# A change to a kernel

A Trainium2 kernel in raw Bass. Each change is traced through the code before it is run; then its result is given, and at the end why.

## The inputs

From the reference program:

~~~python
D_MODEL = 2048
BATCH = 1
SEQ = 512
DEPTH = 1
CHUNK = 64
D_MIX = D_MODEL
SB_HEADS = 8
SB_HEAD_DIM = 128
SB_WIDTH = SB_HEADS * SB_HEAD_DIM
SB_BLOCK = 128
SG_GROUPS = 8
SG_WIDTH = D_MIX - SB_WIDTH
SG_GROUP_DIM = SG_WIDTH // SG_GROUPS
SG_BLOCK = 128
IN_WIDTH = 3 * SB_WIDTH + 2 * SG_WIDTH
PEER_HEADS = 8
PEER_N_KEYS = 128
PEER_N_EXPERTS = PEER_N_KEYS * PEER_N_KEYS
PEER_KEY_DIM = 128
PEER_TOPK = 16
PEER_TOKEN_BLOCK = 128
RMS_EPS = 1e-6
kernel_name = 'hybrid_stickbreak_gmlp_peer'
_drawn_inputs = setup_inputs
def setup_inputs(seed: int = 0) -> dict:
    key = jax.random.key(seed)
    ks = jax.random.split(key, 16)
    f32 = jnp.float32
    nrm = lambda k, shape, scale: jax.random.normal(k, shape, f32) * scale
    gain = lambda k, shape: 1.0 + 0.02 * jax.random.normal(k, shape, f32)
    return {
        'x': jax.random.normal(ks[0], (BATCH, SEQ, D_MODEL), f32),
        'norm_mix': gain(ks[1], (DEPTH, D_MODEL)),
        'w_in': nrm(ks[2], (DEPTH, D_MODEL, IN_WIDTH), D_MODEL ** -0.5),
        'q_norm': gain(ks[3], (DEPTH, SB_HEAD_DIM)),
        'k_norm': gain(ks[4], (DEPTH, SB_HEAD_DIM)),
        'sg_norm': gain(ks[5], (DEPTH, SG_GROUPS, SG_GROUP_DIM)),
        'sg_w': nrm(ks[6], (DEPTH, SG_GROUPS, SG_BLOCK, SG_BLOCK), SG_BLOCK ** -0.5),
        'sg_b': 1.0 + 0.1 * jax.random.normal(ks[7], (DEPTH, SG_GROUPS, SG_BLOCK), f32),
        'out_norm_sb': gain(ks[8], (DEPTH, SB_WIDTH)),
        'out_norm_sg': gain(ks[9], (DEPTH, SG_WIDTH)),
        'w_out': nrm(ks[10], (DEPTH, D_MIX, D_MODEL), D_MIX ** -0.5),
        'norm_ffn': gain(ks[11], (DEPTH, D_MODEL)),
        'peer_w_query': nrm(ks[12], (DEPTH, D_MODEL, PEER_HEADS * 2 * PEER_KEY_DIM), D_MODEL ** -0.5),
        'peer_sub_keys': nrm(ks[13], (DEPTH, 2, PEER_N_KEYS, PEER_KEY_DIM), PEER_KEY_DIM ** -0.5),
        'peer_u': nrm(ks[14], (DEPTH, PEER_N_EXPERTS, D_MODEL), D_MODEL ** -0.5),
        'peer_v': nrm(ks[15], (DEPTH, PEER_N_EXPERTS, D_MODEL), PEER_HEADS ** -0.5),
    }
def setup_inputs(seed=0):
    import zlib
    import numpy as np
    out = dict(_drawn_inputs(seed))
    spreads = {}
    factors = {'q_norm': 5.451,
     'k_norm': 5.368,
     'sg_norm': 4.2,
     'out_norm_sb': 3.449,
     'out_norm_sg': 3.451,
     'norm_ffn': 3.034}
    for name, (base, spread) in spreads.items():
        noise = np.random.default_rng([zlib.crc32(name.encode()), seed]).standard_normal(out[name].shape)
        drawn = base * np.exp(spread * noise) if base else spread * noise
        out[name] = __import__('jax').numpy.asarray(drawn.astype(out[name].dtype))
    for name, factor in factors.items():
        out[name] = (out[name] * factor).astype(out[name].dtype)
    return out
~~~

## The kernel

This version passes the check below. Parts that the changes do not touch are left out, as marked.

~~~python
from contextlib import ExitStack
import concourse.bass as bass
from concourse import mybir
ALU = mybir.AluOpType
ACT = mybir.ActivationFunctionType
AX_X = mybir.AxisListType.X
F32 = mybir.dt.float32
F32R = mybir.dt.float32r
U32 = mybir.dt.uint32
P = 128
SEQ = 512
D = 2048
KD = D // P
HEADS = 8
HD = 128
WIDTH = HEADS * HD
NBANK = 8
BANK = 512
EPS = 1e-6
BIG = 1.0e30
PH = 8
# ... lines 22 to 29 left out
NB = SEQ - P
TB = NB // P
# ... lines 32 to 40 left out
Q_PART, K_PART, V_PART, G_PART, U_PART = range(5)
IN_A, IN_B0, OUT_A, IN_B1, QUERY_A, IN_B2, OUT_B, QUERY_B, AHEAD = 0, 40, 44, 60, 62, 78, 112, 128, 144
# ... lines 43 to 60 left out
    if AHEAD <= n < DOWN:
        return (n - AHEAD - HOT_FIRST) % len(HOT_BATCH) < 2
    if n < BOTH:
        return False
    if n < LAST:
        return (n - BOTH) % 2 == 0 or (n - BOTH) // 2 % 2 == 0
    return (n - LAST) % 2 == 0
ROWS = [("u", s) for s in range(P)] + [("v", s) for s in range(P)] + [("out", 0), ("h", 0)] + \
# ... lines 69 to 75 stand in the diff
N_HOT = NEAR // 4
HOT_RING = 3
HOT_BATCH = (4, 4, 4, 4, 0, 0)
HOT_ROWS = (1, 0, 1, 0, 2, 2)
HOT_AT = [0] * PRE
for _i in range(len(HOT_BATCH) * BATCHES):
    HOT_AT[HOT_FIRST + _i] = HOT_BATCH[_i % len(HOT_BATCH)]
HOT_END = HOT_FIRST + len(HOT_BATCH) * BATCHES
# ... lines 84 to 90 stand in the diff
        for r in range(len(RETRIEVE_ROWS)):
            ROWS_AT[AHEAD + AHEAD_TILE * t + 2 + 2 * r] = 1
    for i in range(HOT_FIRST, HOT_END):
        ROWS_AT[AHEAD + i] = HOT_ROWS[(i - HOT_FIRST) % len(HOT_ROWS)]
    for i in range(HOT_END, PRE):
        ROWS_AT[AHEAD + i] = 2 if i < PRE - 2 else 1
    for n in range(DOWN, BOTH):
        ROWS_AT[n] = 2 if n % 10 == 0 else 1
    left, spots = N_ROWS - sum(ROWS_AT), range(BOTH, LAST)
    for j, n in enumerate(spots):
        ROWS_AT[n] = left * (j + 1) // len(spots) - left * j // len(spots)
    assert sum(ROWS_AT) == N_ROWS and min(ROWS_AT) >= 0
fill_rows()
ROW_POS = [n for n in range(N_PIECES) for _ in range(ROWS_AT[n])]
def row_buffers():
    bufs, prev, last = [], [], {}
    for r in range(N_ROWS):
        have = [0, 1] + ([2] if ROW_POS[r] >= OUT_B else []) + ([3] if r >= P else [])
# ... lines 109 to 111 left out
        last[b] = r
    return bufs, prev
ROW_BUF, ROW_PREV = row_buffers()
ROW_FULL = [sum(32 if ROWS[q][0] == "h" else 16 for q in range(r + 1) if ROW_BUF[q] == ROW_BUF[r])
# ... lines 116 to 120 left out
(IN_NORM_A, IN_NORM_B, MIX_NORM_A, FFN_NORM_A, MIX_NORM_B, FFN_NORM_B) = range(6)
def layer(nc, x, nm, nf, ny, qn, kn, sgn, sgw, sgb, keys, w_in, w_out, w_q, pu, u_rows, pv, v_rows, nf_row, out):
# ... lines 123 to 158 left out
    projB = [at(f"projB_{p}", [P, TB, WIDTH], F32, 96 + 12 * p) for p in range(5)]
    qk_n = at("qk_n", [P, 2, 2, TB, HD], F32, 48)
    qkT = at("qkT", [P, 2, 2, NB], F32, 54)
    sp_t = at("sp_t", [P, 2, 1152], F32, 60)
    sp = at("sp", [P, 2, 1152], F32, 69)
    w_att = at("w_att", [P, 2, 1152], F32, 78)
    sgwB = at("sgwB", [P, HEADS, P], F32, 87)
    sgnB = at("sgnB", [P, WIDTH], F32, 91)
    x1B = at("x1B", [P, TB, D], F32, 108)
    junkB = at("junkB", [P, WIDTH], F32, 140)
# ... lines 169 to 200 left out
    ident = at("ident", [P, P], F32, 192)
    tri = at("tri", [P, P], F32, 192.5)
    neg1 = at("neg1", [P, P], F32, 193)
    keep = at("keep", [P, P], F32, 193.5)
    block_m = at("block_m", [P, P], F32, 194)
# ... lines 206 to 227 left out
    qgain, kgain, sgb_s = part(1), part(1), part(8)
    ss = part(48)
    ss_part = part(16)
# ... lines 231 to 236 left out
    statB = part(72).rearrange("p (s t h) -> p s t h", s=3, t=TB)
    def ss_of(stage, n):
        return ss[:, 8 * stage:8 * stage + n]
    with ExitStack() as ctx:
        ps = ctx.enter_context(nc.psum_tensor("ps", [P, NBANK, BANK], F32))
# ... lines 242 to 244 left out
        s_xa, s_xb, s_sgp = sem("x_a_loaded"), sem("x_b_loaded"), sem("gmlp_loaded")
# ... lines 246 to 250 left out
        row_sq = [sem(f"row_squares_{s}") for s in range(6)]
# ... lines 252 to 256 left out
        in_out_a, in_out_b, sq_made = sem("in_a_copied"), sem("in_b_copied"), sem("head_squares")
        st_var, st_root, st_inv = sem("stats_var"), sem("stats_root"), sem("stats_inv")
# ... lines 259 to 261 left out
        s_sgm, vb_a, mix_a, gated_a = sem("gmlp_a_masked"), sem("vb_a"), sem("mix_a"), sem("gated_a")
# ... lines 263 to 270 left out
        vb_made, mixed, gated = sem("vb_made"), sem("mixed"), sem("gated")
        qk_normed, qk_turned, qkT_out = sem("qk_normed"), sem("qk_turned"), sem("qkT_out")
        z_done, z_step, z_ln = sem("z_done"), sem("z_step"), sem("z_ln")
        sp_made, sp_kept = sem("sp_made"), sem("sp_kept")
        tails, z_blocked, w_made = sem("tails"), sem("z_blocked"), sem("w_made")
        pv_done, y_out = sem("pv_done"), sem("y_out")
# ... lines 277 to 284 left out
        act_made, ahi_made, alo_made = sem("act_made"), sem("a_hi_made"), sem("a_lo_made")
        d_made, y_added = sem("down_done"), sem("expert_y_added")
        gathered = [sem(f"gathered_{b}") for b in range(4)]
        row_used, far_gelu, far_weight = sem("row_used"), sem("far_gelu"), sem("far_weight")
        in_psum = sem("gelu_in_psum")
        s_out0, acc_copied, fold_made, folded, fin, s_stored = (sem("out_a_stored"), sem("acc_copied"), sem("fold_made"),
                                                               sem("folded"), sem("out_added"), sem("out_stored"))
        s_xend, fin_turned = sem("x_end_loaded"), sem("fin_turned")
# ... lines 293 to 298 stand in the diff
            return ap.broadcast_to(shape)
        acc = ps[:, 4:8, :].rearrange("p b n -> p (b n)")
        TURN_BANKS = {IN_NORM_A: (2, 3, 4, 5), MIX_NORM_A: (5, 6, 7, 0), FFN_NORM_A: (2, 3, 4, 0),
                      IN_NORM_B: (2, 3, 4, 5), MIX_NORM_B: (0, 1, 2, 3), FFN_NORM_B: (0, 1, 2, 3)}
        GAIN_OF = {IN_NORM_A: 0, IN_NORM_B: 0, MIX_NORM_A: 1, MIX_NORM_B: 1, FFN_NORM_A: 2, FFN_NORM_B: 2}
        SQ_A = {0: 4, 1: 8, 2: 12, 3: 16, 6: 20, 7: 24}
        SQ_B = {0: 36, 1: 48, 2: 60, 3: 72, 6: 84, 7: 96}
        SP_A, SP_B = {Q_PART: 0, K_PART: 1, G_PART: 2}, {Q_PART: 0, K_PART: 1, G_PART: 2}
        ZB = {0: ((0, 0, TB * P),), 1: ((512, 0, TB * P),), 2: ((896, P, P), (1024, 2 * P, P)),
              3: ((384, 2 * P, P),)}
        def z_col(b, t):
            if b == 0:
                return (t - 1) * P
            if b == 1:
                return 512 + (t - 1) * P
            if b == 2:
                return 896 + (t - 2) * P
            return 384
        @block.sync
        def _(sp_eng):
            cursor = [0]
            def load_upto(last):
                while cursor[0] <= min(last, N_PIECES - 1):
# ... lines 322 to 327 left out
                    elif n < OUT_A:
# ... lines 329 to 355 left out
            sp_eng.dma_start(sgwA[:], sgw).then_inc(s_sgp, 16)
            sp_eng.dma_start(sgnA[:], sgn).then_inc(s_sgp, 16)
# ... lines 358 to 366 left out
            sp_eng.dma_start(sgwB[:], sgw).then_inc(s_sgp, 16)
            sp_eng.dma_start(sgnB[:], sgn).then_inc(s_sgp, 16)
            sp_eng.wait_ge(pv_done, HEADS)
            sp_eng.wait_ge(qk_normed, 2 * HEADS)
# ... lines 371 to 517 left out
        def _(act):
# ... lines 519 to 533 left out
            def turn_hi_b(stage, first, end):
                for k in range(first, end):
                    act.wait_ge(turned[stage], k + 1)
                    act.activation(bT_hi[:, k, :], ps[:, TURN_BANKS[stage][k % 4], 0:NB], ACT.Copy,
                                   scale=gains[:, GAIN_OF[stage], k:k + 1]).then_inc(t_hi[stage], 1)
            squares = [0]
            def square_head(src, dst, n):
# ... lines 541 to 543 left out
                act.activation(sq[:].rearrange("p a n -> p (a n)")[:, j * HD:(j + 1) * HD], src, ACT.Square,
                               accum_out=dst).then_inc(sq_made, 1)
# ... lines 546 to 589 left out
            for i in range(10):
# ... lines 591 to 593 left out
                if i == 1:
                    act.wait_ge(s_xb, 16)
                    act.wait_ge(row_sq[IN_NORM_A], 1)
                    for t in range(TB):
                        act.activation(junk_in[:], x0B[:, t, :], ACT.Square, accum_out=ss_of(IN_NORM_B, 3)[:, t:t + 1])\
                           .then_inc(row_sq[IN_NORM_B], 1)
                        act.wait_ge(row_sq[IN_NORM_B], t + 1)
                    root(IN_NORM_B, TB)
                elif i == 3:
                    act.wait_ge(st_var, 1)
                    act.activation(statA[:, 0:2, :], statA[:, 0:2, :], ACT.Sqrt).then_inc(st_root, 1)
# ... lines 605 to 611 left out
                elif i == 6:
                    zA = ps[:, 2:4, :].rearrange("p b (h n) -> p (b h) n", h=4)
                    act.wait_ge(z_a, 1)
                    act.activation(sptA[:], zA, ACT.Abs).then_inc(z_a_ln, 1)
                    act.wait_ge(z_a_ln, 1)
                    act.activation(sptA[:], sptA[:], ACT.Exp, scale=-1.0).then_inc(z_a_ln, 1)
                    act.wait_ge(z_a_ln, 2)
                    act.activation(sptA[:], sptA[:], ACT.Ln, bias=1.0).then_inc(z_a_ln, 1)
                elif i == 7:
                    act.wait_ge(st_var, 2)
                    act.activation(statA[:, 2, :], statA[:, 2, :], ACT.Sqrt).then_inc(st_root, 1)
                    act.wait_ge(zb_a, 1)
                    act.activation(sptA[:], zA, ACT.Exp).then_inc(w_a, 1)
                elif i == 8:
                    act.wait_ge(pv_a, 1)
                    act.activation(qA[:], ps[:, 5:7, :].rearrange("p b n -> p (b n)"), ACT.Copy).then_inc(y_a, 1)
                    act.wait_ge(y_a, 1)
                    act.activation(junkA[:], qA[:], ACT.Square, accum_out=ss_of(MIX_NORM_A, 2)[:, 0:1])\
                       .then_inc(row_sq[MIX_NORM_A], 1)
# ... lines 631 to 637 left out
            act.wait_ge(row_sq[MIX_NORM_A], 1)
            act.activation(junkA[:], uA[:], ACT.Square, accum_out=ss_of(MIX_NORM_A, 2)[:, 1:2])\
               .then_inc(row_sq[MIX_NORM_A], 1)
# ... lines 641 to 644 left out
            for c in range(4):
                hi_upto(OUT_A + 4 * c + 5)
                act.wait_ge(o_a, c + 1)
                act.wait_ge(row_sq[MIX_NORM_A], 2)
                if c >= 2:
                    act.wait_ge(row_sq[FFN_NORM_A], c - 1)
                act.activation(junkA[:, (c % 2) * BANK:(c % 2 + 1) * BANK], xA[:, c * BANK:(c + 1) * BANK], ACT.Square,
                               accum_out=ss_part[:, c:c + 1]).then_inc(row_sq[FFN_NORM_A], 1)
# ... lines 653 to 656 left out
            def copy_q_turned(c):
# ... lines 658 to 660 left out
                act.activation(qcA[:, c % 2, :], ps[:, 3, :], ACT.Copy).then_inc(qaT_out, 1)
            def copy_score_a(c):
                act.wait_ge(sa_done, c + 1)
                act.activation(scoreA[:, 4 * c:4 * c + 4, :].rearrange("p a n -> p (a n)"), ps[:, SA_BANK[c], :],
                               ACT.Copy).then_inc(sa_out, 1)
            act.wait_ge(mix_a, HEADS)
            for c in range(4):
# ... lines 668 to 674 left out
                if c == 0:
                    act.wait_ge(row_sq[FFN_NORM_A], 4)
                else:
                    act.wait_ge(qa_turned, c)
                act.activation(qrA[:, c % 2, :], ps[:, 1 + c % 2, :], ACT.Copy).then_inc(qa_out, 1)
                for h in range(2):
                    if c >= 2:
                        act.wait_ge(qa_sq, 2 * c + h - 3)
                    act.activation(junkQ[:, 2 * (c % 2) + h, :], ps[:, 1 + c % 2, 256 * h:256 * h + 256], ACT.Square,
                                   accum_out=rqA[:, 2 * c + h:2 * c + h + 1]).then_inc(qa_sq, 1)
            hi_upto(80)
            copy_q_turned(3)
            hi_upto(81)
            copy_score_a(3)
            act.wait_ge(rq_var, 1)
            act.activation(rqA, rqA, ACT.Sqrt).then_inc(rq_root, 1)
            for c in range(1, 10):
                hi_upto(in_b(c, 3) + 2)
                evac_b(c)
# ... lines 694 to 750 stand in the diff
                act.activation(junkB[:, 256 * t:256 * t + 256], projB[Q_PART][:, t, 768:WIDTH], ACT.Square,
                               accum_out=ss_part[:, TB + t:TB + t + 1]).then_inc(row_sq[MIX_NORM_B], 1)
            root(MIX_NORM_B, 2 * TB)
            turn_hi_b(MIX_NORM_B, 0, KD)
            far_next = [0]
            FAR_GELUS = []
            for kind, z, a, count in (("u", z_far, a_far, P), ("u2", z2, a2, G2)):
                for first in range(0, count, U_BATCH):
                    FAR_GELUS.append((ROWS.index((kind, first + U_BATCH - 1)), z[:, first:first + U_BATCH],
                                      a[:, first:first + U_BATCH]))
# ... lines 761 to 766 left out
            act.sem_inc(row_sq[FFN_NORM_B], 2)
            for c in range(4):
                hi_upto(OUT_B + 4 * c + 5)
                for t in range(TB):
                    m = 3 * c + t
                    act.wait_ge(o_b, m + 1)
                    act.wait_ge(row_sq[FFN_NORM_B], m + 1)
                    act.activation(junkB[:, (m % 2) * BANK:(m % 2 + 1) * BANK], x1B[:, t, c * BANK:(c + 1) * BANK],
                                   ACT.Square, accum_out=ss_part[:, 4 * t + c:4 * t + c + 1])\
                       .then_inc(row_sq[FFN_NORM_B], 1)
                far_gelus(OUT_B + 4 * c)
            root(FFN_NORM_B, TB)
            turn_hi_b(FFN_NORM_B, 0, KD)
            def copy_score_b(c):
# ... lines 781 to 783 left out
                for t in range(TB):
                    act.activation(scoreB[t][:, 4 * c:4 * c + 4, :].rearrange("p a n -> p (a n)"), ps[:, t, :],
                                   ACT.Copy).then_inc(sb_out, 1)
            for c in range(4):
# ... lines 788 to 792 left out
                for b in range(4):
# ... lines 794 to 797 left out
                    act.activation(qcB[:, b, :], ps[:, 4 + b, 0:NB], ACT.Copy).then_inc(qb_out, 1)
                    act.activation(sqcB[:, b, :], ps[:, 4 + b, 0:NB], ACT.Square).then_inc(qb_sq, 1)
            copy_score_b(3)
            act.wait_ge(rq_var, 2)
            act.activation(rqB, rqB, ACT.Sqrt).then_inc(rq_root, 1)
# ... lines 803 to 813 left out
            def softmax_exp(m):
                act.wait_ge(sm_sub, m + 1)
                act.activation(ret_b.gate_e[:], ret_b.gate_e[:], ACT.Exp).then_inc(sm_exp, 1)
# ... lines 817 to 831 left out
            def gelu_to_psum(i, bank):
                act.wait_ge(gin_loaded[i % 2], 16 * (i // 2 + 1))
                act.activation(ps[:, bank, 0:NEAR], g_in[i % 2][:], ACT.Copy).then_inc(in_psum, 1)
            def a_hi_of(i, src):
# ... lines 836 to 839 left out
                act.activation(a_hi[:, g % 2, c, :], src, ACT.Copy).then_inc(ahi_made, 1)
# ... lines 841 to 887 left out
        def _(dve):
# ... lines 889 to 924 left out
            def invert_stats(st, n_sq):
                dve.wait_ge(sq_made, n_sq)
                dve.tensor_scalar(st, st, 1.0 / HD, EPS, ALU.mult, ALU.add).then_inc(st_var, 1)
                stats[0] += 1
                dve.wait_ge(st_root, stats[0])
                dve.reciprocal(st, st).then_inc(st_inv, 1)
                dve.wait_ge(st_inv, stats[0])
# ... lines 932 to 981 left out
            for c in range(4):
                lo_upto(OUT_A + 4 * c + 5)
                wait_piece(dve, OUT_A + 4 * c + 3)
                col = xA[:, c * BANK:(c + 1) * BANK]
# ... lines 986 to 1000 left out
            dve.scalar_tensor_tensor(out=h_far[:], in0=xA[:], scalar=ss_of(FFN_NORM_A, 1), in1=nfA[:], op0=ALU.mult,
                                     op1=ALU.mult).then_inc(h_far_made, 1)
# ... lines 1003 to 1069 left out
            def rows_step(count):
                for _ in range(count):
                    one_row(row[0])
                    row[0] += 1
            def one_row(r):
# ... lines 1075 to 1079 left out
                if kind in ("v", "v2") and s % U_BATCH == 0:
# ... lines 1081 to 1083 left out
                    dve.tensor_tensor(a[:, cols], a[:, cols], gate[:, cols], ALU.mult).then_inc(far_weight, 1)
                    dve.wait_ge(far_weight, weighted[0])
                dve.wait_ge(gathered[b], ROW_FULL[r])
                if kind == "u" or kind == "u2":
                    if kind == "u2" and s == 0:
                        dve.wait_ge(row_used, r)
                    dve.tensor_tensor_reduce(out=src, in0=src, in1=h_far[:] if kind == "u" else acc, scale=1.0,
                                             scalar=0.0, op0=ALU.mult, op1=ALU.add, accum_out=z[:, s:s + 1])\
                       .then_inc(row_used, 1)
                elif kind == "v" or kind == "v2":
# ... lines 1094 to 1096 left out
                    if s == 0:
                        dve.tensor_scalar(acc, src, a[:, 0:1], None, ALU.mult).then_inc(row_used, 1)
                    else:
                        dve.scalar_tensor_tensor(out=acc, in0=src, scalar=a[:, s:s + 1], in1=acc, op0=ALU.mult,
                                                 op1=ALU.add).then_inc(row_used, 1)
                elif kind == "out":
                    dve.wait_ge(row_used, r)
                    dve.tensor_tensor(src, acc, src, ALU.add).then_inc(row_used, 1)
                else:
                    dve.wait_ge(row_used, r)
# ... lines 1107 to 1162 stand in the diff
            inverse_rms(MIX_NORM_B, 2 * TB, WIDTH, 3 * TB + 2)
            dve.wait_ge(turned[FFN_NORM_A], KD)
            diagonals(MIX_NORM_B, 2 * TB)
            turn_lo_b(MIX_NORM_B, 0, KD)
            def add_x1(c):
                wait_piece(dve, OUT_B + 4 * c + 3)
                for t in range(TB):
                    col = x1B[:, t, c * BANK:(c + 1) * BANK]
                    dve.tensor_tensor(col, ps[:, 2 + 3 * ((c + 1) % 2) + t, :], col, ALU.add).then_inc(o_b, 1)
            dve.wait_ge(s_x1b, 16)
            for n in range(OUT_B, QUERY_B):
                lo_upto(n + 1)
                if n > OUT_B and n % 4 == 0:
                    add_x1((n - OUT_B) // 4 - 1)
                lo_upto(n + 2)
                rows_step(ROWS_AT[n])
            add_x1(3)
            dve.wait_ge(row_sq[FFN_NORM_B], 14)
            dve.tensor_reduce(ss_of(FFN_NORM_B, TB), ss_part[:, 0:12].rearrange("p (t c) -> p t c", t=TB), AX_X, ALU.add)\
               .then_inc(row_sq[FFN_NORM_B], 1)
            inverse_rms(FFN_NORM_B, TB, D, 15)
            dve.wait_ge(turned[MIX_NORM_B], KD)
            diagonals(FFN_NORM_B, TB)
            turn_lo_b(FFN_NORM_B, 0, KD)
            for n in range(QUERY_B, AHEAD):
                lo_upto(min(n + 2, AHEAD - 1))
                if n == QUERY_B + 1:
# ... lines 1190 to 1192 left out
                    dve.scalar_tensor_tensor(out=x1B[:, TB - 1, :], in0=x1B[:, TB - 1, :],
                                             scalar=ss_of(FFN_NORM_B, TB)[:, TB - 1:TB], in1=nfB[:], op0=ALU.mult,
                                             op1=ALU.mult).then_inc(h3_made, 1)
                rows_step(ROWS_AT[n])
            dve.wait_ge(sb_done, 4)
            dve.tensor_scalar(rqB, ps[:, 3, 0:TB * PH].rearrange("p (t h) -> p t h", t=TB), -1.0 / (2 * HD), EPS,
                              ALU.mult, ALU.add).then_inc(rq_var, 1)
# ... lines 1200 to 1217 left out
            def gate(i, src, n_loaded):
# ... lines 1219 to 1221 left out
                dve.tensor_tensor(dst, dst, g, ALU.mult).then_inc(act_made, 1)
# ... lines 1223 to 1232 left out
            def hot(jj):
                if jj >= HOT_RING:
                    dve.wait_ge(g_mm, jj - HOT_RING + 1)
                first, tok = 4 * (jj % HOT_RING), 4 * jj
# ... lines 1237 to 1239 left out
                dve.tensor_tensor(hot_b[:, first:first + 4, :], bcast(iota[:], [P, 4, NK], 1),
                                  bcast(selT[:, 1, tok:tok + 4], [P, 4, NK], 2), ALU.is_equal).then_inc(hot_made, 1)
# ... lines 1242 to 1298 left out
            def add_out(c):
                for t in range(3):
# ... lines 1301 to 1303 left out
                    col = x_end[t][0:n, c * BANK:(c + 1) * BANK]
# ... lines 1305 to 1320 left out
        def _(pe):
# ... lines 1322 to 1360 left out
            def in_b_piece(c, kq):
                if kq == 0 and c >= 2:
                    pe.wait_ge(in_out_b, 3 * (c - 1))
# ... lines 1364 to 1366 left out
            for i in range(10):
# ... lines 1368 to 1377 left out
                if i == 5:
                    pe.wait_ge(t_lo[IN_NORM_A], KD)
                    for j, src in ((0, qA), (1, kA)):
                        pe.wait_ge(qk_a, j + 1)
                        for h in range(HEADS):
                            pe.transpose(ps[:, 4 + 2 * j + h // 4, (h % 4) * P:(h % 4 + 1) * P],
                                         src[:, h * HD:(h + 1) * HD], ident[:]).then_inc(qkT_a, 1)
# ... lines 1385 to 1407 left out
            pe.wait_ge(s_sgm, 1)
# ... lines 1409 to 1425 left out
            pe.wait_ge(in_out_b, 3)
            turn_a(FFN_NORM_A, 1, lambda k: (xA[:, k * P:(k + 1) * P], diag[:, 0, :]))
            SA_BANK = (4, 0, 4, 0)
            def turn_q(c):
# ... lines 1430 to 1432 left out
                for b in range(4):
                    last = pe.transpose(ps[:, 3, b * P:(b + 1) * P], qrA[:, c % 2, b * P:(b + 1) * P], ident[:])
# ... lines 1435 to 1451 left out
                        turn_q(c - 1)
                if c:
                    scores_a(c - 1)
            in_b_piece(1, 2)
            turn_q(3)
            in_b_piece(1, 3)
            scores_a(3)
            pe.wait_ge(sa_out, 4)
# ... lines 1460 to 1528 stand in the diff
            for c in range(4):
                if c >= 2:
                    pe.wait_ge(o_b, 3 * (c - 1))
                for kq in range(KQ):
                    if c == 0:
                        pe.wait_ge(t_lo[MIX_NORM_B], 4 * kq + 4)
                    piece_b(OUT_B + 4 * c + kq, kq, 2 + 3 * ((c + 1) % 2))
            turn_b(FFN_NORM_B, TB, lambda k, t: (x1B[:, t, k * P:(k + 1) * P], diag[:, t, :]), 0, KD)
            def scores_b(c):
# ... lines 1538 to 1545 left out
                for t in range(TB):
                    for b in range(4):
                        col = t * PH + 2 * c + b // 2
                        last = pe.matmul(ps[:, 3, col:col + 1], sqcB[:, b, t * P:(t + 1) * P], neg1[:, 0:1],
                                         start=(b % 2 == 0), stop=(b % 2 == 1))
                last.then_inc(sb_done, 1)
            for c in range(4):
                for kq in range(KQ):
# ... lines 1554 to 1558 left out
                    for b in range(4):
                        if kq == 0 and c:
                            pe.wait_ge(qb_sq, 4 * (c - 1) + b + 1)
                        for kk in range(4):
                            k = 4 * kq + kk
                            col = slice(kk * BANK + b * P, kk * BANK + (b + 1) * P)
# ... lines 1565 to 1627 left out
            def down(s, use, v4, c, par, own=None):
                hi, lo = ring_hi[place(AHEAD + s)], ring_lo[place(AHEAD + s)]
                pe.wait_ge(lo_ok[SLOT[AHEAD + s]], use)
                for j in range(4):
# ... lines 1632 to 1636 left out
                    for e in range(GROUP):
                        col = slice(e * BANK + j * P, e * BANK + (j + 1) * P)
# ... lines 1639 to 1730 left out
~~~

## The check

Each version is built for the chip and then run in the instruction-level simulator with its race detector on. The run must end, and the outputs must be finite and agree with the reference within bounds. A version can fail by a data race, a semaphore race, a deadlock, NaN or inf, wrong values, a read of memory that it has not written, or a refusal by the build. The simulator fills memory that was never written with NaN and refuses most reads of bytes that still belong to an earlier tile.

## Change 1, to the kernel above

~~~diff
--- before.py
+++ after.py
@@ -69,7 +69,7 @@
        [("u2", s) for s in range(G2)] + [("v2", s) for s in range(G2)]
 N_ROWS = len(ROWS)
 ROWS_AT = [0] * N_PIECES
-ATTEND_ROWS = 20
+ATTEND_ROWS = (2, 2, 2, 2, 2, 2, 2, 0)
 AHEAD_TILE = 12
 HOT_FIRST = 3 * AHEAD_TILE + 1
 RETRIEVE_ROWS = (4, 8, 12, 16, 20)
@@ -84,7 +84,7 @@
 def fill_rows():
     for n in range(92, OUT_B):
         ROWS_AT[n] = 2
-    ROWS_AT[OUT_B - 1] += ATTEND_ROWS
+    ROWS_AT[OUT_B - 1] += sum(ATTEND_ROWS)
     for n in range(OUT_B, AHEAD - 1):
         ROWS_AT[n] = 1 if n % 4 == 3 and n < QUERY_B else 2
     for t in range(3):
@@ -293,6 +293,15 @@
         block = ctx.enter_context(nc.Block())
         def wait_piece(eng, n):
             eng.wait_ge(freed[SLOT[n]], USE[n])
+        def z_of(n):
+            first = 1 + 3 * (n % 2)
+            return ps[:, first:first + 3, :].rearrange("p b n -> p (b n)")
+        def y_bank(n):
+            return 7 * (n % 2)
+        def turn_bank(n, j):
+            return 7 * ((n + 1 + j) % 2)
+        def mix_bank(h):
+            return 7 * ((h // 2 + 1 + h) % 2)
         def bcast(ap, shape, *axes):
             for a in axes:
                 ap = ap.unsqueeze(a)
@@ -694,57 +703,60 @@
                 if c == 3:
                     act.wait_ge(sm_sub, 1)
                     act.activation(ret_a.gate_e[:], ret_a.gate_e[:], ACT.Exp).then_inc(sm_exp, 1)
-            act.wait_ge(st_var, 3)
-            st = statB.rearrange("p s t h -> p (s t h)")
-            act.activation(st, st, ACT.Sqrt).then_inc(st_root, 1)
-            def copy_qk(n):
-                for j, gain in ((0, qgain), (1, kgain)):
-                    act.wait_ge(qk_turned, 2 * n + j + 1)
-                    act.activation(qkT[:, n % 2, j, :], ps[:, 7 * j, 0:NB], ACT.Copy, scale=gain).then_inc(qkT_out, 1)
+                elif c == 8:
+                    act.wait_ge(st_var, 3)
+                    st = statB.rearrange("p s t h -> p (s t h)")
+                    act.activation(st, st, ACT.Sqrt).then_inc(st_root, 1)
+            def copy_qk(n, j):
+                act.wait_ge(qk_turned, 2 * n + j + 1)
+                act.activation(qkT[:, n % 2, j, :], ps[:, turn_bank(n, j), 0:NB], ACT.Copy, scale=(qgain, kgain)[j])\
+                   .then_inc(qkT_out, 1)
             def square_y(half, t, n):
                 act.wait_ge(row_sq[MIX_NORM_B], n)
                 act.activation(junkB[:], projB[(Q_PART, U_PART)[half]][:, t, :], ACT.Square,
                                accum_out=ss_of(MIX_NORM_B, 6)[:, half * TB + t:half * TB + t + 1])\
                    .then_inc(row_sq[MIX_NORM_B], 1)
+            def softplus_parts(n):
+                z = z_of(n)[:, 0:1152]
+                act.wait_ge(z_done, n + 1)
+                act.activation(sp_t[:, n % 2, :], z, ACT.Abs).then_inc(z_step, 1)
+                act.wait_ge(z_step, 2 * n + 1)
+                act.activation(sp_t[:, n % 2, :], sp_t[:, n % 2, :], ACT.Exp, scale=-1.0).then_inc(z_step, 1)
+                act.wait_ge(z_step, 2 * n + 2)
+                act.activation(sp_t[:, n % 2, :], sp_t[:, n % 2, :], ACT.Ln, bias=1.0).then_inc(z_ln, 1)
+            def weights(n):
+                act.wait_ge(z_blocked, 2 * n + 2)
+                act.activation(w_att[:, n % 2, :], z_of(n)[:, 0:1152], ACT.Exp).then_inc(w_made, 1)
+            def copy_y(n):
+                act.wait_ge(pv_done, n + 1)
+                act.activation(projB[Q_PART][:, :, n * HD:(n + 1) * HD],
+                               ps[:, y_bank(n), 0:NB].rearrange("p (t c) -> p t c", t=TB), ACT.Copy).then_inc(y_out, 1)
             act.sem_inc(row_sq[MIX_NORM_B], 1)
-            copy_qk(0)
-            copy_qk(1)
-            for i in range(HEADS // 2):
-                for ab in range(2):
-                    n = 2 * i + ab
-                    z = ps[:, 1 + 3 * ab:4 + 3 * ab, :].rearrange("p b n -> p (b n)")[:, 0:1152]
-                    act.wait_ge(z_done, n + 1)
-                    act.activation(sp_t[:, ab, :], z, ACT.Abs).then_inc(z_step, 1)
-                for ab in range(2):
-                    act.wait_ge(z_step, 4 * i + 1 + ab)
-                    act.activation(sp_t[:, ab, :], sp_t[:, ab, :], ACT.Exp, scale=-1.0).then_inc(z_step, 1)
-                for ab in range(2):
-                    n = 2 * i + ab
-                    act.wait_ge(z_step, 4 * i + 3 + ab)
-                    act.activation(sp_t[:, ab, :], sp_t[:, ab, :], ACT.Ln, bias=1.0).then_inc(z_ln, 1)
-                for ab in range(2):
-                    n = 2 * i + ab
-                    if n + 2 < HEADS:
-                        copy_qk(n + 2)
-                for ab in range(2):
-                    n = 2 * i + ab
-                    z = ps[:, 1 + 3 * ab:4 + 3 * ab, :].rearrange("p b n -> p (b n)")[:, 0:1152]
-                    act.wait_ge(z_blocked, 2 * n + 2)
-                    act.activation(w_att[:, ab, :], z, ACT.Exp).then_inc(w_made, 1)
-                if i == 0:
+            for n in range(2):
+                copy_qk(n, 0)
+                copy_qk(n, 1)
+            softplus_parts(0)
+            for n in range(HEADS):
+                if n:
+                    weights(n - 1)
+                if n >= 2:
+                    copy_y(n - 2)
+                if n + 2 < HEADS:
+                    copy_qk(n + 2, 0)
+                    copy_qk(n + 2, 1)
+                if n + 1 < HEADS:
+                    softplus_parts(n + 1)
+                if n >= HEADS - TB:
                     act.wait_ge(gated, HEADS)
-                if i < TB:
-                    square_y(1, i, i + 1)
-                else:
-                    for t in range(TB):
-                        act.wait_ge(row_sq[MIX_NORM_B], TB + t + 1)
-                        act.activation(junkB[:, 0:768], projB[Q_PART][:, t, 0:768], ACT.Square,
-                                       accum_out=ss_part[:, t:t + 1]).then_inc(row_sq[MIX_NORM_B], 1)
-                for ab in range(2):
-                    n = 2 * i + ab
-                    act.wait_ge(pv_done, n + 1)
-                    act.activation(projB[Q_PART][:, :, n * HD:(n + 1) * HD],
-                                   ps[:, 7 * ab, 0:NB].rearrange("p (t c) -> p t c", t=TB), ACT.Copy).then_inc(y_out, 1)
+                    square_y(1, n - HEADS + TB, n - HEADS + TB + 1)
+            for t in range(TB):
+                act.wait_ge(y_out, HEADS - 2)
+                act.wait_ge(row_sq[MIX_NORM_B], TB + t + 1)
+                act.activation(junkB[:, 0:768], projB[Q_PART][:, t, 0:768], ACT.Square,
+                               accum_out=ss_part[:, t:t + 1]).then_inc(row_sq[MIX_NORM_B], 1)
+            weights(HEADS - 1)
+            copy_y(HEADS - 2)
+            copy_y(HEADS - 1)
             act.wait_ge(y_out, HEADS)
             for t in range(TB):
                 act.wait_ge(row_sq[MIX_NORM_B], 2 * TB + 1)
@@ -1107,56 +1119,69 @@
                     dve.tensor_copy(acc, src).then_inc(row_used, 1)
             for n in range(92, OUT_B):
                 lo_upto(n)
-                rows_step(ROWS_AT[n] - (ATTEND_ROWS if n == OUT_B - 1 else 0))
-            invert_stats(statB.rearrange("p s t h -> p (s t h)"), SQ_B[7])
-            dve.wait_ge(s_sgp, 64)
-            dve.memset(sgwB[64:128, :, 0:64], 0.0).then_inc(s_sgm, 1)
-            dve.wait_ge(in_out_b, 30)
-            for h in range(HEADS):
+                if n == 108:
+                    invert_stats(statB.rearrange("p s t h -> p (s t h)"), SQ_B[7])
+                rows_step(ROWS_AT[n] - (sum(ATTEND_ROWS) if n == OUT_B - 1 else 0))
+            wait_piece(dve, OUT_B - 1)
+            def norm_qk(n):
+                for j in range(2):
+                    if n >= 2:
+                        dve.wait_ge(qk_turned, 2 * (n - 2) + j + 1)
+                    dve.tensor_tensor(qk_n[:, n % 2, j, :, :], projB[j][:, :, n * HD:(n + 1) * HD],
+                                      statB[:, j, :, n:n + 1].broadcast_to([P, TB, HD]), ALU.mult)\
+                       .then_inc(qk_normed, 1)
+            def norm_v(h):
                 cols = slice(h * HD, (h + 1) * HD)
                 for t in range(TB):
                     dve.scalar_tensor_tensor(out=projB[G_PART][:, t, cols], in0=projB[G_PART][:, t, cols],
                                              scalar=statB[:, 2, t, h:h + 1], in1=sgnB[:, cols],
                                              op0=ALU.mult, op1=ALU.mult).then_inc(vb_made, 1)
-            def norm_qk(i):
-                for ab in range(2):
-                    n = 2 * i + ab
-                    for j in range(2):
-                        dve.tensor_tensor(qk_n[:, ab, j, :, :], projB[j][:, :, n * HD:(n + 1) * HD],
-                                          statB[:, j, :, n:n + 1].broadcast_to([P, TB, HD]), ALU.mult)\
-                           .then_inc(qk_normed, 1)
-            norm_qk(0)
-            for h in range(HEADS):
+            def gate_u(h):
                 cols = slice(h * HD, (h + 1) * HD)
                 dve.wait_ge(mixed, h + 1)
                 dve.scalar_tensor_tensor(out=projB[U_PART][:, :, cols],
-                                         in0=ps[:, h, 0:NB].rearrange("p (t c) -> p t c", t=TB),
+                                         in0=ps[:, mix_bank(h), 0:NB].rearrange("p (t c) -> p t c", t=TB),
                                          scalar=sgb_s[:, h:h + 1], in1=projB[U_PART][:, :, cols],
                                          op0=ALU.add, op1=ALU.mult).then_inc(gated, 1)
-            for i in range(HEADS // 2):
-                if i < HEADS // 2 - 1:
-                    dve.wait_ge(qk_turned, 4 * i + 4)
-                    norm_qk(i + 1)
-                rows_step(2)
-                for ab in range(2):
-                    n = 2 * i + ab
-                    z = ps[:, 1 + 3 * ab:4 + 3 * ab, :].rearrange("p b n -> p (b n)")
-                    dve.wait_ge(z_ln, n + 1)
-                    dve.scalar_tensor_tensor(out=sp[:, ab, :], in0=z[:, 0:1152], scalar=0.0, in1=sp_t[:, ab, :],
-                                             op0=ALU.max, op1=ALU.add).then_inc(sp_made, 1)
-                    dve.wait_ge(sp_made, n + 1)
-                    two = sp[:, ab, 384:640].rearrange("p (b n) -> p b n", n=P)
-                    dve.tensor_tensor(two, two, bcast(keep[:], [P, 2, P], 1), ALU.mult).then_inc(sp_kept, 1)
-                    dve.tensor_tensor(sp[:, ab, 896:1024], sp[:, ab, 896:1024], keep[:], ALU.mult)\
-                       .then_inc(sp_kept, 1)
-                for ab in range(2):
-                    n = 2 * i + ab
-                    z = ps[:, 1 + 3 * ab:4 + 3 * ab, :].rearrange("p b n -> p (b n)")
-                    dve.wait_ge(tails, n + 1)
-                    two = z[:, 384:640].rearrange("p (b n) -> p b n", n=P)
-                    dve.tensor_tensor(two, two, bcast(block_m[:], [P, 2, P], 1), ALU.add).then_inc(z_blocked, 1)
-                    dve.tensor_tensor(z[:, 896:1024], z[:, 896:1024], block_m[:], ALU.add).then_inc(z_blocked, 1)
-                rows_step(ATTEND_ROWS // (HEADS // 2) - 2)
+            def keep_sp(n):
+                dve.wait_ge(z_ln, n + 1)
+                sp_n = sp[:, n % 2, :]
+                dve.scalar_tensor_tensor(out=sp_n, in0=z_of(n)[:, 0:1152], scalar=0.0, in1=sp_t[:, n % 2, :],
+                                         op0=ALU.max, op1=ALU.add).then_inc(sp_made, 1)
+                dve.wait_ge(sp_made, n + 1)
+                two = sp_n[:, 384:640].rearrange("p (b n) -> p b n", n=P)
+                dve.tensor_tensor(two, two, bcast(keep[:], [P, 2, P], 1), ALU.mult).then_inc(sp_kept, 1)
+                dve.tensor_tensor(sp_n[:, 896:1024], sp_n[:, 896:1024], keep[:], ALU.mult).then_inc(sp_kept, 1)
+            def block_z(n):
+                dve.wait_ge(tails, n + 1)
+                z = z_of(n)
+                two = z[:, 384:640].rearrange("p (b n) -> p b n", n=P)
+                dve.tensor_tensor(two, two, bcast(block_m[:], [P, 2, P], 1), ALU.add).then_inc(z_blocked, 1)
+                dve.tensor_tensor(z[:, 896:1024], z[:, 896:1024], block_m[:], ALU.add).then_inc(z_blocked, 1)
+            norm_qk(0)
+            norm_qk(1)
+            dve.wait_ge(in_out_b, 30)
+            dve.wait_ge(s_sgp, 64)
+            dve.memset(sgwB[64:128, :, 0:64], 0.0).then_inc(s_sgm, 1)
+            norm_v(0)
+            norm_v(1)
+            norm_qk(2)
+            keep_sp(0)
+            for n in range(HEADS):
+                if n:
+                    block_z(n - 1)
+                if n + 3 < HEADS:
+                    norm_qk(n + 3)
+                rows_step(ATTEND_ROWS[n])
+                if n < HEADS // 2:
+                    gate_u(2 * n)
+                    gate_u(2 * n + 1)
+                    if n < HEADS // 2 - 1:
+                        norm_v(2 * n + 2)
+                        norm_v(2 * n + 3)
+                if n + 1 < HEADS:
+                    keep_sp(n + 1)
+            block_z(HEADS - 1)
             dve.wait_ge(row_sq[MIX_NORM_B], 3 * TB + 1)
             dve.tensor_tensor(ss_of(MIX_NORM_B, TB), ss_part[:, 0:TB], ss_part[:, TB:2 * TB], ALU.add)\
                .then_inc(row_sq[MIX_NORM_B], 1)
@@ -1460,69 +1485,84 @@
             for c in range(2, 10):
                 for kq in range(KQ):
                     in_b_piece(c, kq)
-            pe.wait_ge(s_sgm, 3)
             pe.wait_ge(in_out_b, 30)
             pe.wait_ge(rq_inv, 1)
-            for h in range(HEADS):
+            def turn_qk(n, j):
+                pe.wait_ge(qk_normed, 2 * n + j + 1)
+                for t in range(TB):
+                    last = pe.transpose(ps[:, turn_bank(n, j), t * P:(t + 1) * P], qk_n[:, n % 2, j, t, :], ident[:])
+                last.then_inc(qk_turned, 1)
+            def mix(h):
                 pe.wait_ge(vb_made, TB * (h + 1))
-                pe.matmul(ps[:, h, 0:NB].rearrange("p (t c) -> p t c", t=TB), sgwB[:, h, :],
+                pe.matmul(ps[:, mix_bank(h), 0:NB].rearrange("p (t c) -> p t c", t=TB), sgwB[:, h, :],
                           projB[G_PART][:, :, h * HD:(h + 1) * HD], start=True, stop=True).then_inc(mixed, 1)
-            def turn_qk(i):
-                for ab in range(2):
-                    n = 2 * i + ab
-                    for j in range(2):
-                        pe.wait_ge(qk_normed, 2 * n + (j + 1))
-                        if n:
-                            pe.wait_ge(qkT_out, 2 * n - 2 + j + 1)
-                        for t in range(TB):
-                            last = pe.transpose(ps[:, 7 * j, t * P:(t + 1) * P], qk_n[:, ab, j, t, :], ident[:])
-                        last.then_inc(qk_turned, 1)
             def key_block(n, b):
                 return kT0[:, n, :] if b == 0 else qkT[:, n % 2, 1, (b - 1) * P:b * P]
             def value_block(n, b):
                 cols = slice(n * HD, (n + 1) * HD)
                 return vA[:, cols] if b == 0 else projB[V_PART][:, b - 1, cols]
-            pe.wait_ge(gated, HEADS)
-            turn_qk(0)
-            for i in range(HEADS // 2):
-                for ab in range(2):
-                    n = 2 * i + ab
-                    z = ps[:, 1 + 3 * ab:4 + 3 * ab, :].rearrange("p b n -> p (b n)")
-                    pe.wait_ge(qkT_out, 2 * n + 2)
-                    fresh = {0, 512, 1024}
-                    for b in (0, 3, 1, 2):
-                        for col, first, width in ZB[b]:
-                            last = pe.matmul(z[:, col:col + width], key_block(n, b), qkT[:, ab, 0, first:first + width],
-                                             start=col in fresh, stop=True, skip_group_check=True)
-                    last.then_inc(z_done, 1)
-                if i < HEADS // 2 - 1:
-                    if i:
-                        pe.wait_ge(y_out, 2 * i)
-                    turn_qk(i + 1)
-                for ab in range(2):
-                    n = 2 * i + ab
-                    z = ps[:, 1 + 3 * ab:4 + 3 * ab, :].rearrange("p b n -> p (b n)")
-                    pe.wait_ge(sp_kept, 2 * n + 2)
-                    for b in range(4):
-                        for b2 in range(b, 4):
-                            for col2, first2, width2 in ZB[b2]:
-                                col = z_col(b, 1 + first2 // P)
-                                last = pe.matmul(z[:, col:col + width2], tri[:] if b2 == b else neg1[:],
-                                                 sp[:, ab, col2:col2 + width2], start=False, stop=True,
-                                                 skip_group_check=True)
-                    last.then_inc(tails, 1)
-                for ab in range(2):
-                    n = 2 * i + ab
-                    pe.wait_ge(w_made, n + 1)
-                    if not ab:
-                        pe.wait_ge(qkT_out, 4 * i + (4 if i == HEADS // 2 - 1 else 8))
-                    for t in range(1, 4):
-                        for b in range(t + 1):
-                            at1 = z_col(b, t)
-                            last = pe.matmul(ps[:, 7 * ab, (t - 1) * P:t * P], w_att[:, ab, at1:at1 + P],
-                                             value_block(n, b), start=(t == 1 and b == 0), stop=(b == t),
+            def scores_of(n):
+                z = z_of(n)
+                pe.wait_ge(qkT_out, 2 * n + 2)
+                if n >= 2:
+                    pe.wait_ge(w_made, n - 1)
+                fresh = {0, 512, 1024}
+                for b in (0, 3, 1, 2):
+                    for col, first, width in ZB[b]:
+                        last = pe.matmul(z[:, col:col + width], key_block(n, b), qkT[:, n % 2, 0, first:first + width],
+                                         start=col in fresh, stop=True, skip_group_check=True)
+                last.then_inc(z_done, 1)
+            def tails_of(n):
+                z = z_of(n)
+                pe.wait_ge(sp_kept, 2 * n + 2)
+                for b in range(4):
+                    for b2 in range(b, 4):
+                        for col2, first2, width2 in ZB[b2]:
+                            col = z_col(b, 1 + first2 // P)
+                            last = pe.matmul(z[:, col:col + width2], tri[:] if b2 == b else neg1[:],
+                                             sp[:, n % 2, col2:col2 + width2], start=False, stop=True,
                                              skip_group_check=True)
-                    last.then_inc(pv_done, 1)
+                last.then_inc(tails, 1)
+            def values_of(n):
+                pe.wait_ge(w_made, n + 1)
+                for t in range(1, 4):
+                    for b in range(t + 1):
+                        at1 = z_col(b, t)
+                        last = pe.matmul(ps[:, y_bank(n), (t - 1) * P:t * P], w_att[:, n % 2, at1:at1 + P],
+                                         value_block(n, b), start=(t == 1 and b == 0), stop=(b == t),
+                                         skip_group_check=True)
+                last.then_inc(pv_done, 1)
+            turn_qk(0, 0)
+            turn_qk(0, 1)
+            for j in range(2):
+                pe.wait_ge(qkT_out, 2 - j)
+                turn_qk(1, j)
+            scores_of(0)
+            for n in range(HEADS):
+                if n >= 2:
+                    pe.wait_ge(gated, min(2 * n, HEADS))
+                    if n > HEADS // 2:
+                        pe.wait_ge(qkT_out, min(2 * n + 3, 2 * HEADS))
+                    values_of(n - 2)
+                if n + 2 < HEADS:
+                    pe.wait_ge(qkT_out, 2 * n + 4)
+                    if n:
+                        pe.wait_ge(gated, min(2 * n, HEADS))
+                    turn_qk(n + 2, 0)
+                    if n >= 2:
+                        pe.wait_ge(y_out, n - 1)
+                    turn_qk(n + 2, 1)
+                if n + 1 < HEADS:
+                    scores_of(n + 1)
+                if n < HEADS // 2:
+                    pe.wait_ge(s_sgm, 3)
+                    for j in range(2):
+                        pe.wait_ge(qkT_out, 2 * n + 5 + j)
+                        mix(2 * n + j)
+                tails_of(n)
+            for n in (HEADS - 2, HEADS - 1):
+                pe.wait_ge(y_out, n - 1)
+                values_of(n)
             turn_b(MIX_NORM_B, 2 * TB,
                    lambda k, t: (projB[(Q_PART, U_PART)[k // HEADS]][:, t, k % HEADS * P:(k % HEADS + 1) * P],
                                  diag[:, k // HEADS * TB + t, :]), 0, KD)
~~~

### Trace

**Step 1. Hunks in order.**
- `ATTEND_ROWS` becomes a tuple summing to 14, was 20. `fill_rows` uses the sum, so `ROWS_AT`, `ROW_POS` and the row buffers shift.
- New helpers: `z_of` (banks 1-3 or 4-6), `y_bank`, `turn_bank` and `mix_bank` (0 or 7).
- ACT: the third `st_var` sqrt moves to c == 8. The attention loop goes per head: qkT, sp_t, w_att, projB[Q], junkB.
- DVE: `invert_stats` moves to n == 108, `wait_piece(dve, OUT_B - 1)` is added, and norm, gate, keep and block work is interleaved with rows.
- PE: gMLP mixing shares banks 0 and 7 with transposes and values; waits on qkT_out, gated, y_out and w_made are rewritten.

**Step 2. Statistics at n = 108: a deadlock?** DVE has done `lo_upto(108)`, then waits sq_made 96 (c = 7), raises st_var to 3 and waits st_root 3. ACT serves it after `hi_upto(in_b(8, 3) + 2)` = 109 and `evac_b(8)`. Chunk 8 is pieces 104-107, whose lo halves exist. ACT needs only one piece beyond DVE; OUT_A code already runs hi and lo two beyond the piece waited for. Staging lines are left out, but nothing printed makes a cycle. The last squares into statB are c = 7, so the inverse is complete.

**Step 3. Does `norm_qk(0)` before in_out_b 30 read unfinished projB?** It follows `wait_piece(dve, 111)`. PE's piece 108 (c = 9, kq = 0) waits `in_out_b >= 3 * (c - 1)` = 24, so chunks 0-7 are evacuated: Q, K, V and G. Only Q and K are read. qk_n at 48-54 KiB reuses memory whose earlier owner is not printed; if it is the operand of the B projection, piece 111 is its last reader and the added wait covers it. U and gMLP inputs follow `in_out_b 30` and `s_sgp 64`. The s_sgm target stays 3 and the B memset still adds one.

**Step 4. Bank map.** turn: even n gives j0→7, j1→0; odd n gives j0→0, j1→7. mix h = 0..7: 7,0,0,7,7,0,0,7. y: even 0, odd 7. ACT increments qkT_out in the order (n,0) = 2n+1, (n,1) = 2n+2.

**Step 5. PE on banks 0 and 7, each write against the previous reader.**
- Start: (0,0)→7, (0,1)→0; (1,0)→0 after qkT_out 2; (1,1)→7 after 1. Both right.
- n=0: qkT_out 4, then (2,0)→7 and (2,1)→0. mix(0)→7 after 5, mix(1)→0 after 6: exactly the copies of (2,0) and (2,1).
- n=1: gated 2, (3,0)→0 and (3,1)→7. mix(2)→0 after 7, mix(3)→7 after 8.
- n=2: gated 4, values(0)→0 over mix(2). (4,0)→7 over mix(3). y_out 1, (4,1)→0. mix(4)→7 after 9, mix(5)→0 after 10.
- n=3: gated 6, values(1)→7 over mix(4); (5,0)→0 over mix(5); y_out 2, (5,1)→7. mix(6)→0 after 11, mix(7)→7 after 12.
- n=4: gated 8, values(2)→0, (6,0)→7; y_out 3, (6,1)→0.
- n=5: qkT_out 13 frees bank 7 for values(3); 14 frees bank 0 for (7,0); y_out 4, (7,1)→7.
- n=6: 15 frees bank 0 for values(4). n=7: 16 frees bank 7 for values(5).
- Tail: y_out 5, values(6)→0; y_out 6, values(7)→7.
No unguarded neighbour, so no collision here. `start=True` on each first transpose or group clears bits only in a bank with no open group.

**Step 6. z banks.** `scores_of(2)` waits w_made 1, the exp of head 0, which followed both z_blocked increments. In the middle, scores(5) waits 4; scores(7) waits 6 (head 5's exp), also exact. Within a head the chain z_done, z_step 2n+1 and 2n+2, z_ln, sp_kept, tails, z_blocked, w_made hands the banks between engines one at a time. Column order and `fresh` are unchanged.

**Step 7. SBUF slots.**
- qk_n: `norm_qk(n)` waits qk_turned 2(n-2)+j+1, its slot's reader.
- qkT: `copy_qk(n+2)` follows `softplus_parts(n)`, which waited z_done n+1.
- sp_t: `softplus_parts(n+1)` follows `weights(n-1)`, whose z_blocked comes after `keep_sp(n-1)` and its sp_made wait.
- sp: `keep_sp(n+1)` follows `block_z(n-1)`, which waited tails n.
- w_att: weights(2) follows copy_y(0), which waited pv_done 1; weights(7) follows copy_y(5).
- projB[Q]: copy_y(n) writes head n's columns, long since read by norm_qk(n).

**Step 8. Could the interleaving lock?** First trip: DVE does heads 0-2 and keep_sp(0), which needs only scores(0). Then norm_qk(3) needs qk_turned 3 and 4, issued up front. gate_u(0) needs mix(0): qkT_out 5, from copy_qk(2,0), which follows softplus_parts(0) only. PE reaches tails(0) after sp_kept 2, already given. PE n=1 wants gated 2 (given by DVE n=0) and w_made 1; block_z(0) at DVE n=1 supplies it from tails(0). Middle, n=5: values(3) wants w_made 4 from ACT n=4, scores(6) w_made 5 from ACT n=5, itself from block_z(4) after tails(4). Last: weights(6) at ACT n=7 uses tails(6); copy_y(5) uses values(5); then y_out is 6 for the squares and the PE tail. weights(7) uses tails(7), and values(7) follows. Every edge points back to an earlier step.

**Step 9. Squares and junkB.** junkB at 140-144 KiB overlaps projB[G] t = 2 (132-144). Its first write follows `gated, HEADS`, hence all mixing. row_sq: seed 1; square_y waits 1, 2, 3; the 768-column squares wait 4, 5, 6 and y_out 6 (heads 0-5 = 768 columns); the remainder waits 7 and reaches 10 = 3*TB+1, which DVE awaits.

**Step 10. Reused memory after attention.** The x1B load at 108-132 covers K and V; SP waits pv_done 8 and qk_normed 16, still 16 increments. MIX_NORM_B turns in banks 0-3 depend on diagonals made after y_out 8.

**Step 11. Rows.** DVE takes ROWS_AT[111] - 14 = 2, then 14 in the loop: consistent. Rows before OUT_B fall from 60 to 54; through the retrieval tiles, 133 to 127. So u row 127 lands at AHEAD+37 and v row 128 at AHEAD+39. The latter needs its far gelu before it. FAR_GELUS is keyed by row index, but its calls in that region are left out, so a missed point there cannot be ruled out. The acc banks 4-7 are first used later than before, which is the safer direction. Remaining rows go over BOTH..LAST with the assertion on the sum.

**Step 12. Operands.** Transposes, PSUM reads by ACT and DVE, and the AP shapes match the former ones. Each DVE instruction has one PSUM tensor; no new kind of instruction.

**Step 13. Weighing.** No printed line fails. The riskiest new access is values_of(3) and (4) into banks shared with transposes, closed by `pe.wait_ge(qkT_out, min(2 * n + 3, 2 * HEADS))`; mixing in the same banks is closed by `2 * n + 5 + j` and `gated`. Residual doubt lies in the shifted row schedule and the early qk_n write over an unprinted owner. The forecast is a pass.

Verdict before the run: it passes the check (chance of passing: 82 in 100).

### Result

The version passed the check. It also gave the right result on a Trainium2 chip.

## Why change 1 passed

A near version failed with a data race:

~~~text
PsumBankConflict: PSUM bank conflict (core 0): PE WRITE(ps) and the earlier Activation READ(ps) both use PSUM bank 7, partitions 0-31, and nothing orders them: the earlier instruction is Activation instruction #395 and engine PE is only synchronized with Activation instructions through #394.
Prior Instruction I-4175 : ACT Activation wait:S[qk_turned]>=13 out=[dt.float32@qkT_94_set:[[1536, 128], [1, 384]]] in=[dt.float32@ps_set+3584:[[4096, 128], [1, 384]], 0, dt.float32@small_171_set+48:[[320, 128], [1, 1]], 0] func=ActivationFunctionType.Copy  update:S[qkT_out]++1
[cut]
~~~

From that version to this one:

~~~diff
--- before.py
+++ after.py
@@ -1542,4 +1542,6 @@
                 if n >= 2:
                     pe.wait_ge(gated, min(2 * n, HEADS))
+                    if n > HEADS // 2:
+                        pe.wait_ge(qkT_out, min(2 * n + 3, 2 * HEADS))
                     values_of(n - 2)
                 if n + 2 < HEADS:
@@ -1559,7 +1561,7 @@
                         mix(2 * n + j)
                 tails_of(n)
-            pe.wait_ge(qkT_out, 2 * HEADS)
-            values_of(HEADS - 2)
-            values_of(HEADS - 1)
+            for n in (HEADS - 2, HEADS - 1):
+                pe.wait_ge(y_out, n - 1)
+                values_of(n)
             turn_b(MIX_NORM_B, 2 * TB,
                    lambda k, t: (projB[(Q_PART, U_PART)[k // HEADS]][:, t, k % HEADS * P:(k % HEADS + 1) * P],
~~~

Banks 0 and 7 carry transposes, mixing and values in turn. The tightest place is PE at n = 5, where `values_of(3)` writes bank 7. Head 6's first transpose was put there at n = 4, since `turn_bank(6, 0)` is 7, and ACT reads it in `copy_qk(6, 0)`. The line `pe.wait_ge(qkT_out, min(2 * n + 3, 2 * HEADS))` waits for 13, exactly that copy's increment.

The near version lacks it. `w_made` 4 comes from `weights(3)`, which ACT issues at its n = 4 before the copy, and `gated` 8 is a DVE count. The message names the read: ACT #395, `qk_turned` >= 13, bank 7, a 384-column copy into qkT. PE was synchronized only through #394, likely `copy_y(2)`, which `y_out` 3 covered before the second transpose of head 6. The PE writer is not named; it is likely `values_of(3)`.

The same line gives 15 at n = 6 for bank 0 and 16 at n = 7 for bank 7. At n = 4 it is not needed: bank 0 last held `mix(6)`, read by DVE, and `gated` 8 covers it.

The rule is in the PSUM page of the Trainium skill: two engines on one bank and quadrant must be ordered by a semaphore, as the chip does not arbitrate. This version also gave the right result on the chip.

The trace in hindsight. The forecast was right. Step 5 decided it: its "qkT_out 13 frees bank 7 for values(3)" is the pair behind the near version's message, and its bank map and counts hold on recount. Step 12 is false: "Each DVE instruction has one PSUM tensor". The multiplies in `norm_qk` and `norm_v` have none, and `block_z` has PSUM as input and output; the true fact is at most one PSUM tensor input. Step 3 rested on a guess about who owned qk_n's memory, step 11 on left-out far gelu calls, and step 2 partly on left-out staging. The pass settles these doubts for this version. Step 11's counts, 60 to 54 and 133 to 127, recount correctly.

To carry over. When a pipelining change makes several kinds of PE output share a PSUM bank, list each bank's writers in PE order and check that a wait before each write covers the previous tenant's reader, including trips where an intermediate tenant has run out.
